# A change to a kernel

A Trainium2 kernel in Tile. Each change is traced through the code before it is run; then its result is given, and at the end why.

## The inputs

From the reference program:

~~~python
D_MODEL = 1024
BATCH = 1
SEQ = 2048
DEPTH = 2
N_A_LAYERS = DEPTH // 2
N_B_LAYERS = DEPTH - N_A_LAYERS
CHUNK = 128
A_EXPAND = 2
A_WIDTH = A_EXPAND * D_MODEL
A_GROUPS = 16
A_GROUP_DIM = A_WIDTH // A_GROUPS
HEAD_DIM = 64
N_Q_HEADS = D_MODEL // HEAD_DIM
N_KV_HEADS = max(1, N_Q_HEADS // 8)
Q_PER_KV = N_Q_HEADS // N_KV_HEADS
B_WIDTH = N_Q_HEADS * HEAD_DIM
KV_WIDTH = N_KV_HEADS * HEAD_DIM
WINDOW = 128
ROPE_THETA = 10000.0
EPS = 1e-5
kernel_name = "yoco_gmlp_swa_sink_hybrid"
_drawn_inputs = setup_inputs
def setup_inputs(seed: int = 0) -> dict:
    key = jax.random.key(seed)
    ks = jax.random.split(key, 20)
    f32 = jnp.float32
    nrm = lambda k, shp, sc: jax.random.normal(k, shp, f32) * sc
    return {
        "x": nrm(ks[0], (BATCH, SEQ, D_MODEL), 1.0),
        "a_norm_g": 1.0 + nrm(ks[1], (N_A_LAYERS, D_MODEL), 0.02),
        "a_w_in": nrm(ks[2], (N_A_LAYERS, D_MODEL, 3 * A_WIDTH), D_MODEL ** -0.5),
        "a_ln_g": 1.0 + nrm(ks[3], (N_A_LAYERS, A_WIDTH), 0.02),
        "a_ln_b": nrm(ks[4], (N_A_LAYERS, A_WIDTH), 0.02),
        "a_ws": nrm(ks[5], (N_A_LAYERS, A_GROUPS, CHUNK, CHUNK), 0.5 * CHUNK ** -0.5),
        "a_bs": 1.0 + nrm(ks[6], (N_A_LAYERS, A_GROUPS, CHUNK), 0.02),
        "a_w_out": nrm(ks[7], (N_A_LAYERS, A_WIDTH, D_MODEL), 0.5 * A_WIDTH ** -0.5),
        "kv_norm_g": 1.0 + nrm(ks[8], (D_MODEL,), 0.02),
        "w_kv": nrm(ks[9], (D_MODEL, 2 * KV_WIDTH), D_MODEL ** -0.5),
        "b_kv": nrm(ks[10], (2 * KV_WIDTH,), 0.02),
        "b_norm_g": 1.0 + nrm(ks[11], (N_B_LAYERS, D_MODEL), 0.02),
        "b_w_in": nrm(ks[12], (N_B_LAYERS, D_MODEL, 2 * B_WIDTH), D_MODEL ** -0.5),
        "b_bq": nrm(ks[13], (N_B_LAYERS, B_WIDTH), 0.02),
        "b_sinks": nrm(ks[14], (N_B_LAYERS, N_Q_HEADS), 1.0),
        "b_w_out": nrm(ks[15], (N_B_LAYERS, B_WIDTH, D_MODEL), B_WIDTH ** -0.5),
        "final_norm_g": 1.0 + nrm(ks[16], (D_MODEL,), 0.02),
    }
def setup_inputs(seed=0):
    import zlib
    import numpy as np
    out = dict(_drawn_inputs(seed))
    spreads = {}
    factors = {'a_norm_g': 5.861,
     'a_ln_g': 8.0,
     'a_ln_b': 8.0,
     'a_bs': 8.0,
     'kv_norm_g': 8.0,
     'b_kv': 4.956,
     'b_norm_g': 8.0,
     'b_bq': 8.0,
     'b_sinks': 64.0,
     'final_norm_g': 8.179}
    for name, (base, spread) in spreads.items():
        noise = np.random.default_rng([zlib.crc32(name.encode()), seed]).standard_normal(out[name].shape)
        drawn = base * np.exp(spread * noise) if base else spread * noise
        out[name] = __import__('jax').numpy.asarray(drawn.astype(out[name].dtype))
    for name, factor in factors.items():
        out[name] = (out[name] * factor).astype(out[name].dtype)
    return out
~~~

## The kernel

This version passes the check below. Lines that stand in the diff are not repeated here, as marked.

~~~python
# ... lines 1 to 3 stand in the diff
import concourse.bass as bass
import concourse.tile as tile
from concourse import mybir
from concourse._compat import with_exitstack
from concourse.masks import make_identity
F32 = mybir.dt.float32
F32R = mybir.dt.float32r
AF = mybir.ActivationFunctionType
ALU = mybir.AluOpType
P = 128
S = 2048
D = 1024
KD = D // P
TB = 512
NB = S // TB
TT = TB // P
AW = 2048
NJ = AW // P
NQ = 4
HD = 64
RING = 6
EPS = 1e-5
SC = HD ** -0.5
NEG = -3.0e38
# ... lines 28 to 33 stand in the diff
    nc = tc.nc
    V, A, G, PE = nc.vector, nc.scalar, nc.gpsimd, nc.tensor
# ... lines 36 to 42 stand in the diff
    hD = [[dram.tile([P, TB], F32, name=f"h{b}_{k}", tag=f"h{b}_{k}") for k in range(KD)] for b in range(NB)]
    rD = [dram.tile([P, TB], F32, name=f"r{b}", tag=f"r{b}") for b in range(NB)]
    wkvD = [dram.tile([P, 1024], F32, name=f"wkv{i}", tag=f"wkv{i}") for i in range(2)]
    wqgD = [dram.tile([P, 1024], F32, name=f"wqg{i}", tag=f"wqg{i}") for i in range(16)]
    def slot(dt=F32):
        return gen.tile([P, TB], dt, name="s", tag="s")
    def bank():
        return psum.tile([P, 512], F32, name="ps", tag="ps")
    ident = glob.tile([P, P], F32, name="ident")
    make_identity(nc, ident)
    ident_r = glob.tile([P, P], F32R, name="ident_r")
# ... lines 54 to 60 stand in the diff
    g_sb = glob.tile([P, 4, KD], F32, name="g_sb")
    nc.sync.dma_start(g_sb, gains)
    a_g, kv_g, b_g, f_g = (g_sb[:, i, :] for i in range(4))
    def split(hi, lo, src, lo_eng=None):
        A.copy(hi, src)
        (lo_eng or V).tensor_tensor(lo, src, hi.bitcast(F32), ALU.subtract)
    def mm3(ps, ah, al, bh, bl, first, last):
# ... lines 68 to 80 stand in the diff
    def fetch():
        if pos[0] >= len(order):
            return
        raw = wpool.tile([P, 1024], F32, name="w_raw", bufs=W_RAW_BUFS)
        nc.sync.dma_start(raw, order[pos[0]])
        wh = wpool.tile([P, 1024], F32R, name="w_hi")
        wl = wpool.tile([P, 1024], F32R, name="w_lo")
        split(wh, wl, raw)
        pos[0] += 1
        ready.append((wh, wl))
    def weights():
        while len(ready) < LOOKAHEAD:
            if pos[0] >= len(order):
                break
            fetch()
        return ready.popleft()
    def sumsq_step(acc, src):
        sq = slot()
        A.activation(sq, src, AF.Square)
        if acc is None:
# ... lines 101 to 122 stand in the diff
        ws_sb = ac.tile([P, NJ, P], F32, name="ws_sb")
        nc.sync.dma_start(ws_sb, wsT)
        G.affine_select(out=ws_sb, in_=ws_sb, pattern=[[0, NJ], [1, P]], base=0, channel_multiplier=-1,
                        compare_op=ALU.is_ge, fill=0.0)
        lngb_sb = ac.tile([P, 2, NJ], F32, name="lngb_sb")
        nc.sync.dma_start(lngb_sb, lngb)
        ln_g, ln_b = lngb_sb[:, 0, :], lngb_sb[:, 1, :]
        cb = ac.tile([P, NJ, P], F32, name="cb")
        nc.sync.dma_start(cb.rearrange("p j t -> p (j t)"), bs.partition_broadcast(P))
        def load_x(b):
            xr, acc = [], None
            for k in range(KD):
                t = slot()
                nc.sync.dma_start(t, xT[b, k])
# ... lines 137 to 144 stand in the diff
                h = xpool.tile([P, TB], F32R, name="x_hi")
                l = xpool.tile([P, TB], F32R, name="x_lo")
                split(h, l, xr[k])
                xh.append(h)
                xl.append(l)
            return xh, xl
        def make_cb():
            for q in range(4):
                ps = bank()
                PE.matmul(ps, ones, ws_sb[:, 4 * q:4 * q + 4, :], start=True, stop=True)
                for i in range(4):
                    j = 4 * q + i
                    V.scalar_tensor_tensor(cb[:, j, :], ps[:, i * P:(i + 1) * P], ln_b[:, j:j + 1], cb[:, j, :],
                                           ALU.mult, ALU.add)
        pre_jobs = [(wkv[i], wkvD[i], kv_g[:, 4 * i:4 * i + 4], 4) for i in range(2)]
        pre_jobs += [(wqg[i], wqgD[i], b_g[:, 4 * (i % 2):4 * (i % 2) + 4], 4) for i in range(8)]
        pre_jobs += [(wqg[i], wqgD[i], b_g, 8) for i in range(8, 16)]
        def prescale():
            if not pre_jobs:
                return
            src, dst, g, nk = pre_jobs.pop(0)
            w = pre.tile([P, 1024], F32, name="pw")
            nc.sync.dma_start(w, src)
            w3 = w.rearrange("p (k n) -> p k n", k=nk)
            G.tensor_tensor(w3, w3, g[:, :, None].broadcast_to([P, nk, 1024 // nk]), ALU.mult)
            nc.sync.dma_start(dst, w)
        def vphase(xh, xl):
            vt = [[None] * 4 for _ in range(TT)]
            st = [sm.tile([P, 4, 6], F32, name="bst", bufs=8) for _ in range(TT)]
            for cbk in range(4):
                pss = [bank() for _ in range(TT)]
                for u in range(4):
                    wh, wl = weights()
                    wh = wh.rearrange("p (k n) -> p k n", k=2)
                    wl = wl.rearrange("p (k n) -> p k n", k=2)
                    for t in range(TT):
                        for k2 in range(2):
# ... lines 182 to 187 stand in the diff
                    V.bn_stats(st[t][:, cbk, :], v)
                    vt[t][cbk] = v
            for t in range(TT):
                mv = sm.tile([P, 2], F32, name="mv")
                V.bn_aggr(mv, st[t])
                ve = sm.tile([P, 1], F32, name="ve")
                V.tensor_scalar(ve, mv[:, 1:2], EPS, None, ALU.add)
                rs = sm.tile([P, 1], F32, name="rs")
                G.tensor_tensor(rs, ve, neghalf, ALU.pow)
# ... lines 197 to 209 stand in the diff
            psm = bank()
            for t in range(TT):
                PE.matmul(psm[:, t * P:(t + 1) * P], vt[t][j // 4][:, (j % 4) * P:(j % 4 + 1) * P], ws_sb[:, j, :],
                          start=True, stop=True)
            sv = slot()
            V.scalar_tensor_tensor(sv.rearrange("p (c t) -> p c t", c=TT), psm.rearrange("p (c t) -> p c t", c=TT),
                                   ln_g[:, j:j + 1], cb[:, j, None, :].broadcast_to([P, TT, P]), ALU.mult, ALU.add)
            V.tensor_tensor(sv, psu, sv, ALU.mult)
            G.tensor_tensor(sv, sv, sg, ALU.mult)
            h, l = slot(F32R), slot(F32R)
            split(h, l, sv)
            yh.append(h)
            yl.append(l)
        def outproj_a(b, yh, yl):
            acc = None
# ... lines 225 to 266 stand in the diff
    nc.sync.dma_start(bq_sb, bq.partition_broadcast(P))
    bkv_sb = bc.tile([P, 256], F32, name="bkv_sb")
    nc.sync.dma_start(bkv_sb, bkv.partition_broadcast(P))
    sink_sb = bc.tile([P, 16], F32, name="sink_sb")
    nc.sync.dma_start(sink_sb, sinks.partition_broadcast(P))
    kst = bc.tile([P, 2, 2, RING, P], F32R, name="kst")
# ... lines 273 to 297 stand in the diff
        n = nt * nh * HD
        a, bb = slot()[:, :n], slot()[:, :n]
        av, bv = (z.rearrange("p (t h d) -> p t h d", t=nt, h=nh) for z in (a, bb))
        G.tensor_tensor(av, src, cs, ALU.mult)
        V.tensor_tensor(bv, src, sn, ALU.mult)
        a2, b2 = (z.rearrange("p (n f d) -> p n f d", f=2, d=32) for z in (a, bb))
        V.tensor_tensor(a2[:, :, 0, :], a2[:, :, 0, :], b2[:, :, 1, :], ALU.subtract)
        V.tensor_tensor(a2[:, :, 1, :], a2[:, :, 1, :], b2[:, :, 0, :], ALU.add)
        return a
    def natural(ps, t2, t, w2, hh, hl):
        for k in range(KD):
            wh, wl = w2[k // 4]
# ... lines 310 to 344 stand in the diff
        qs = slot()
        V.tensor_tensor(qs.rearrange("p (t n) -> p t n", t=2), ps.rearrange("p (t n) -> p t n", t=2),
# ... lines 347 to 369 stand in the diff
        if c == 0:
            band, m0, halves = slice(0, RING, RING - 1), 2, (cur, prv)
        elif cur == 0:
            band, m0, halves = slice(0, RING, RING - 1), 0, (cur, prv)
        else:
            band, m0, halves = slice(prv, cur + 1), 1, (prv, cur)
        kv = q // 2
        mask = msk[:, m0:m0 + 2, :].rearrange("p a k -> p (a k)")
        mx = sm.tile([P, 4], F32, name="mx")
        den = sm.tile([P, 4], F32, name="den")
        sp = []
        for hp in range(2):
            ps = bank()
            s = slot()
# ... lines 384 to 390 stand in the diff
                h = 2 * hp + h2
                V.tensor_tensor_reduce(s[:, h2 * 256:(h2 + 1) * 256], ps[:, h2 * 256:(h2 + 1) * 256], mask, scale=1.0,
                                       scalar=NEG, op0=ALU.add, op1=ALU.max, accum_out=mx[:, h:h + 1])
            sp.append(s)
        sk = sink_sb[:, 4 * q:4 * q + 4]
        m = sm.tile([P, 4], F32, name="m")
        V.scalar_tensor_tensor(m, mx, SC, sk, ALU.mult, ALU.max)
        nm = sm.tile([P, 4], F32, name="nm")
        V.tensor_scalar(nm, m, -1.0, None, ALU.mult)
        es = sm.tile([P, 4], F32, name="es")
        V.tensor_tensor(es, sk, m, ALU.subtract)
        A.activation(es, es, AF.Exp)
        for h in range(4):
            sh = sp[h // 2][:, (h % 2) * 256:(h % 2 + 1) * 256]
            A.activation(sh, sh, AF.Exp, bias=nm[:, h:h + 1], scale=SC, accum_out=den[:, h:h + 1])
        V.tensor_tensor(den, den, es, ALU.add)
        rd = sm.tile([P, 4], F32, name="rd")
        V.reciprocal(rd, den)
        for h in range(4):
# ... lines 410 to 428 stand in the diff
            for ck in range(2):
                w = vst[:, halves[ck], kv, par:par + 2, :].rearrange("p r d -> p (r d)")
                for x in pT[ck]:
# ... lines 432 to 506 stand in the diff
    x = f("x")[0]
    w_in, w_out = f("a_w_in")[0], f("a_w_out")[0]
    bw_in, bw_out = f("b_w_in")[0], f("b_w_out")[0]
    w_kv = f("w_kv")
    a = {}
    a["xT"] = c(x.reshape(NB, TB, KD, P).transpose(0, 2, 3, 1))
    a["wv"] = c(w_in[:, AW:2 * AW].reshape(4, 2, P, 4, 512).transpose(3, 0, 2, 1, 4)).reshape(16, P, 1024)
    ug = np.stack([w_in[:, :AW], w_in[:, 2 * AW:]])
    a["wug"] = c(ug.reshape(2, KD, P, NJ, P).transpose(3, 0, 2, 1, 4)).reshape(32, P, 1024)
    a["wao"] = c(w_out.reshape(2, 8, P, KD, P).transpose(3, 0, 2, 1, 4)).reshape(16, P, 1024)
    a["wkv"] = c(w_kv.reshape(2, 4, P, 256).transpose(0, 2, 1, 3)).reshape(2, P, 1024)
# ... lines 518 to 524 stand in the diff
    a["gains"] = c(gains.reshape(4, KD, P).transpose(2, 0, 1))
    a["lngb"] = c(np.stack([f("a_ln_g")[0], f("a_ln_b")[0]]).reshape(2, NJ, P).transpose(2, 0, 1))
    a["bq"] = c(f("b_bq")[0])
    a["bkv"] = c(f("b_kv"))
    a["sinks"] = c(f("b_sinks")[0])
    inv = np.power(np.float32(10000.0), -np.arange(0, HD, 2, dtype=np.float32) / np.float32(HD)).astype(np.float32)
    ang = np.arange(S, dtype=np.float32)[:, None] * inv[None, :]
    cs = np.stack([np.cos(ang), np.sin(ang)], axis=1).astype(np.float32)
    cs = np.concatenate([cs, cs], axis=-1)
    a["rot"] = c(cs.reshape(NB, TT, P, 2, HD).transpose(0, 2, 3, 1, 4))
    qi, kj = np.arange(P)[:, None], np.arange(P)[None, :]
    neg = np.float32(NEG)
    mc = np.where(kj <= qi, np.float32(0), neg)
    mp = np.where(kj > qi, np.float32(0), neg)
    a["masks"] = c(np.stack([mc, mp, mc, np.full((P, P), neg)], axis=1).astype(np.float32))
    return a
_INS = ["xT", "wv", "wug", "wao", "wkv", "wqg", "wbo", "wsT", "bs", "gains", "lngb", "bq", "bkv", "sinks",
        "rot", "masks"]
def build(arrays):
    import concourse.bacc as _bacc
    nc = _bacc.Bacc("TRN2", target_bir_lowering=False, num_devices=1)
    args = [nc.dram_tensor(f"in_{n}", arrays[n].shape, F32, kind="ExternalInput").ap() for n in _INS]
    args.append(nc.dram_tensor("out_T", (D, S), F32, kind="ExternalOutput").ap())
    with tile.TileContext(nc) as tc:
        trunk(tc, *args)
    return nc
def kernel(**inputs):
    from concourse.bass_utils import run_bass_kernel_spmd as _run
    arrays = _layout(inputs)
    nc = build(arrays)
    r = _run(nc, [{f"in_{n}": arrays[n] for n in _INS}], core_ids=[0])
    return np.ascontiguousarray(r.results[0]["out_T"].T).reshape(1, S, D)
~~~

## The check

Each version is built for the chip and then run in the instruction-level simulator with its race detector on. The run must end, and the outputs must be finite and agree with the reference within bounds. A version can fail by a data race, a semaphore race, a deadlock, NaN or inf, wrong values, a read of memory that it has not written, or a refusal by the build. The simulator fills memory that was never written with NaN and refuses most reads of bytes that still belong to an earlier tile. Tile gives a tile its slot at its first write; tiles of one tag take their slots in the order in which the code first writes them, while other ready work may be reordered; a deadlock over slots is found when the kernel is built. The race detector takes semaphore waits and drains, with what follows from them, as order. Queue order serves between TensorE's matmuls and transposes, except in the row-tile case below; on another engine it does not order a compute instruction's write after an earlier compute instruction's read, whatever the distance. It also counts as data races, when nothing orders them, two engines on one PSUM bank and 32-partition quadrant, reads included; two matmuls from different row tiles of one tiling mode into one bank and quadrant; and two Pool instructions in which different Q7 cores both read or both write the same 16 partitions, the cores being counted from each operand's start partition. A wait on an engine's compute instruction covers its earlier compute instructions. Most reads of SBUF or PSUM bytes last written under another tensor's name are refused, padding included.

## Change 1, to the kernel above

~~~diff
--- before.py
+++ after.py
@@ -1,3 +1,4 @@
+import heapq
 from collections import deque
 from contextlib import ExitStack
 import numpy as np
@@ -28,6 +29,12 @@
 W_RAW_BUFS = 3
 W_BUFS = 4
 LOOKAHEAD = 3
+GEN_BUFS = 40
+PIECES = "k00 k01 q00 q01 g00 q10 q11 g01 q20 q21 g10 q30 q31 g11 g20 g21 g30 g31".split()
+ATT0 = 10
+ATT_STEP = 1.7
+S_T = 3
+T_PV = 1
 @with_exitstack
 def trunk(ctx: ExitStack, tc: tile.TileContext, xT, wv, wug, wao, wkv, wqg, wbo, wsT, bs, gains, lngb,
           bq, bkv, sinks, rot, masks, out):
@@ -36,7 +43,7 @@
     glob = ctx.enter_context(tc.tile_pool(name="glob", bufs=1))
     wpool = ctx.enter_context(tc.tile_pool(name="wpool", bufs=W_BUFS))
     xpool = ctx.enter_context(tc.tile_pool(name="xpool", bufs=8))
-    gen = ctx.enter_context(tc.tile_pool(name="gen", bufs=43))
+    gen = ctx.enter_context(tc.tile_pool(name="gen", bufs=GEN_BUFS))
     sm = ctx.enter_context(tc.tile_pool(name="sm", bufs=6))
     psum = ctx.enter_context(tc.tile_pool(name="psum", bufs=8, space=bass.MemoryType.PSUM))
     dram = ctx.enter_context(tc.tile_pool(name="dram", bufs=1, space=bass.MemoryType.DRAM))
@@ -54,7 +61,7 @@
     V.tensor_copy(ident_r, ident)
     ones = glob.tile([P, P], F32, name="ones")
     V.memset(ones, 1.0)
-    inv_d = glob.tile([P, 1], F32, name="inv_d")
+    inv_d = glob.tile([P, P], F32, name="inv_d")
     V.memset(inv_d, 1.0 / D)
     neghalf = glob.tile([P, 1], F32, name="neghalf")
     V.memset(neghalf, -0.5)
@@ -68,13 +75,30 @@
         PE.matmul(ps, ah, bh, start=first, stop=False)
         PE.matmul(ps, ah, bl, start=False, stop=False)
         PE.matmul(ps, al, bh, start=False, stop=last)
+    now = [0]
+    events = []
+    def at(when, fn):
+        heapq.heappush(events, (when, len(seq), fn))
+        seq.append(0)
+    seq = []
+    def after(n, fn):
+        at(now[0] + n, fn)
+    def half():
+        now[0] += 1
+        while events and events[0][0] <= now[0]:
+            heapq.heappop(events)[2]()
     order = []
     for b in range(NB):
         order += [wv[i] for i in range(16)] + [wug[i] for i in range(32)] + [wao[i] for i in range(16)]
     for b in range(NB):
-        order += [wkvD[0], wkvD[1]]
-        for q in range(NQ):
-            order += [wqgD[2 * q], wqgD[2 * q + 1], wqgD[8 + 2 * q], wqgD[9 + 2 * q]]
+        for p in PIECES:
+            kind, i, j = p[0], int(p[1]), int(p[2])
+            if kind == "k" and j == 0:
+                order += wkvD
+            elif kind == "q" and j == 0:
+                order += wqgD[2 * i:2 * i + 2]
+            elif kind == "g":
+                order.append(wqgD[8 + 2 * i + j])
         order += [wbo[i] for i in range(8)]
     ready = deque()
     pos = [0]
@@ -101,22 +125,53 @@
             return sq
         G.tensor_tensor(acc, acc, sq, ALU.add)
         return acc
-    def rnorm(acc):
+    def rnorm(acc, done, wait=2):
+        def first():
+            ps = bank()
+            PE.matmul(ps, inv_d, acc, start=True, stop=True)
+            dg = slot()
+            d3 = dg.rearrange("p (c t) -> p c t", c=TT)
+            idb = ident[:, None, :].broadcast_to([P, TT, P])
+            V.tensor_tensor(d3, ps.rearrange("p (c t) -> p c t", c=TT), idb, ALU.mult)
+            m4 = sm.tile([P, TT], F32, name="m4")
+            V.tensor_reduce(m4, d3, mybir.AxisListType.X, ALU.add)
+            V.tensor_scalar(m4, m4, EPS, None, ALU.add)
+            r4 = sm.tile([P, TT], F32, name="r4")
+            G.tensor_tensor(r4, m4, neghalf.broadcast_to([P, TT]), ALU.pow)
+            V.tensor_tensor(d3, idb, r4[:, :, None].broadcast_to([P, TT, P]), ALU.mult)
+            def second():
+                ps2 = bank()
+                PE.matmul(ps2, ones, dg, start=True, stop=True)
+                r = slot()
+                A.copy(r, ps2)
+                done(r)
+            after(wait, second) if wait else second()
+        after(wait, first) if wait else first()
+    def proj(xh, xl):
+        wh, wl = weights()
         ps = bank()
-        for c in range(TT):
-            PE.matmul(ps[:, c:c + 1], acc[:, c * P:(c + 1) * P], inv_d, start=True, stop=True)
-        m4 = sm.tile([P, TT], F32, name="m4")
-        V.tensor_scalar(m4, ps[:, 0:TT], EPS, None, ALU.add)
-        r4 = sm.tile([P, TT], F32, name="r4")
-        G.tensor_tensor(r4, m4, neghalf.broadcast_to([P, TT]), ALU.pow)
-        dg = slot()
-        V.tensor_tensor(dg.rearrange("p (c t) -> p c t", c=TT), ident[:, None, :].broadcast_to([P, TT, P]),
-                        r4[:, :, None].broadcast_to([P, TT, P]), ALU.mult)
-        ps2 = bank()
-        PE.matmul(ps2, ones, dg, start=True, stop=True)
-        r = slot()
-        A.copy(r, ps2)
-        return r
+        for k in range(KD):
+            ks = slice(k * P, (k + 1) * P)
+            mm3(ps, wh[:, ks], wl[:, ks], xh[k], xl[k], k == 0, k == KD - 1)
+            if k % 4 == 3:
+                half()
+        return ps
+    def hn_steps(b, hh, hl):
+        box = []
+        def step(k):
+            if not box:
+                r = slot()
+                nc.sync.dma_start(r, rD[b])
+                box.append(r)
+            raw = slot()
+            nc.sync.dma_start(raw, hD[b][k])
+            G.tensor_tensor(raw, raw, box[0], ALU.mult)
+            h = xpool.tile([P, TB], F32R, name="x_hi")
+            l = xpool.tile([P, TB], F32R, name="x_lo")
+            split(h, l, raw)
+            hh.append(h)
+            hl.append(l)
+        return [lambda k=k: step(k) for k in range(KD)]
     with ExitStack() as actx:
         ac = actx.enter_context(tc.tile_pool(name="ac", bufs=1))
         pre = actx.enter_context(tc.tile_pool(name="pre", bufs=2))
@@ -137,8 +192,7 @@
                 xr.append(t)
                 acc = sumsq_step(acc, t)
             return xr, acc
-        def make_xn(xr, acc):
-            r = rnorm(acc)
+        def make_xn(xr, r):
             xh, xl = [], []
             for k in range(KD):
                 V.scalar_tensor_tensor(xr[k], xr[k], a_g[:, k:k + 1], r, ALU.mult, ALU.mult)
@@ -182,6 +236,8 @@
                             k = 2 * u + k2
                             ts = slice(t * P, (t + 1) * P)
                             mm3(pss[t], xh[k][:, ts], xl[k][:, ts], wh[:, k2, :], wl[:, k2, :], k == 0, k == KD - 1)
+                        if t % 2:
+                            half()
                 for t in range(TT):
                     v = slot()
                     A.copy(v, pss[t])
@@ -197,13 +253,6 @@
                 for cbk in range(4):
                     V.tensor_scalar(vt[t][cbk], vt[t][cbk], mv[:, 0:1], rs, ALU.subtract, ALU.mult)
             return vt
-        def proj(xh, xl):
-            wh, wl = weights()
-            ps = bank()
-            for k in range(KD):
-                ks = slice(k * P, (k + 1) * P)
-                mm3(ps, wh[:, ks], wl[:, ks], xh[k], xl[k], k == 0, k == KD - 1)
-            return ps
         def gate(j, vt, psu, psg, yh, yl):
             sg = slot()
             A.activation(sg, psg, AF.Silu)
@@ -225,42 +274,52 @@
             for n in range(KD):
                 xr = slot()
                 nc.sync.dma_start(xr, xT[b, n])
-                w2 = [weights(), weights()]
                 ps = bank()
                 for c in range(NJ):
-                    wh, wl = w2[c // 8]
+                    if c % 8 == 0:
+                        wh, wl = weights()
                     cs = slice((c % 8) * P, (c % 8 + 1) * P)
                     mm3(ps, wh[:, cs], wl[:, cs], yh[c], yl[c], c == 0, c == NJ - 1)
+                    if c % 4 == 3:
+                        half()
                 V.tensor_tensor(xr, ps, xr, ALU.add)
                 nc.sync.dma_start(hD[b][n], xr)
                 acc = sumsq_step(acc, xr)
-            r = rnorm(acc)
-            nc.sync.dma_start(rD[b], r)
+            rnorm(acc, lambda r: nc.sync.dma_start(rD[b], r), 3)
         xr, acc = load_x(0)
-        make_cb()
-        xh, xl = make_xn(xr, acc)
+        got = []
+        rnorm(acc, got.append, 0)
+        xh, xl = make_xn(xr, got.pop())
+        after(8, make_cb)
         for b in range(NB):
             vt = vphase(xh, xl)
             yh, yl = [], []
             pend = None
             for j in range(NJ):
                 psu = proj(xh, xl)
-                psg = proj(xh, xl)
                 if pend:
                     gate(*pend)
+                psg = proj(xh, xl)
                 pend = (j, vt, psu, psg, yh, yl)
                 if j % 3 == 0:
                     prescale()
-                if j == 10 and b + 1 < NB:
-                    nxt = load_x(b + 1)
+                if b + 1 < NB:
+                    if j == 9:
+                        nxt, acc = load_x(b + 1)
+                    if j == 12:
+                        rnorm(acc, got.append, 2)
             gate(*pend)
             if b + 1 < NB:
-                xh, xl = make_xn(*nxt)
+                xh, xl = make_xn(nxt, got.pop())
+            else:
+                while pre_jobs:
+                    prescale()
+                hn0 = ([], [])
+                for k, f in enumerate(hn_steps(0, *hn0)):
+                    after(k + 4, f)
             outproj_a(b, yh, yl)
-        while pre_jobs:
-            prescale()
     bc = ctx.enter_context(tc.tile_pool(name="bc", bufs=1))
-    sgp = ctx.enter_context(tc.tile_pool(name="sgp", bufs=2))
+    qp = ctx.enter_context(tc.tile_pool(name="qp", bufs=2))
     msk = bc.tile([P, 4, P], F32, name="msk")
     nc.sync.dma_start(msk, masks)
     bq_sb = bc.tile([P, D], F32, name="bq_sb")
@@ -273,25 +332,6 @@
     vst = bc.tile([P, RING, 2, 3, HD], F32R, name="vst")
     V.memset(kst[:, :, :, RING - 1, :].bitcast(F32), 0.0)
     V.memset(vst[:, RING - 1].bitcast(F32), 0.0)
-    def load_h(b):
-        raws = []
-        for k in range(KD):
-            t = slot()
-            nc.sync.dma_start(t, hD[b][k])
-            raws.append(t)
-        r = slot()
-        nc.sync.dma_start(r, rD[b])
-        return raws, r
-    def make_hn(raws, r):
-        hh, hl = [], []
-        for k in range(KD):
-            G.tensor_tensor(raws[k], raws[k], r, ALU.mult)
-            h = xpool.tile([P, TB], F32R, name="x_hi")
-            l = xpool.tile([P, TB], F32R, name="x_lo")
-            split(h, l, raws[k])
-            hh.append(h)
-            hl.append(l)
-        return hh, hl
     def rope(src, nh, t0, nt, tab):
         cs = tab[:, 0, t0:t0 + nt, None, :].broadcast_to([P, nt, nh, HD])
         sn = tab[:, 1, t0:t0 + nt, None, :].broadcast_to([P, nt, nh, HD])
@@ -310,35 +350,44 @@
             ks = slice((k % 4) * 256, (k % 4 + 1) * 256)
             ts = slice(t * P, (t + 1) * P)
             mm3(ps[:, t2 * 256:(t2 + 1) * 256], hh[k][:, ts], hl[k][:, ts], wh[:, ks], wl[:, ks], k == 0, k == KD - 1)
-    def kv_block(b, hh, hl, tab):
-        w2 = [weights(), weights()]
-        for tp in range(2):
-            ps = bank()
-            for t2 in range(2):
-                natural(ps, t2, 2 * tp + t2, w2, hh, hl)
-            kvs = slot()
-            kv3 = kvs.rearrange("p (t n) -> p t n", t=2)
-            V.tensor_tensor(kv3, ps.rearrange("p (t n) -> p t n", t=2), bkv_sb[:, None, :].broadcast_to([P, 2, 256]),
-                            ALU.add)
-            c0 = b * TT + 2 * tp
-            kr = rope(kv3[:, :, 0:P].rearrange("p t (h d) -> p t h d", h=2), 2, 2 * tp, 2, tab)
-            kr = kr.rearrange("p (t h d) -> p t h d", t=2, h=2)
+        half()
+    def kv_piece(b, tp, w2, hh, hl, tab):
+        if not w2:
+            w2.extend([weights(), weights()])
+        ps = bank()
+        for t2 in range(2):
+            natural(ps, t2, 2 * tp + t2, w2, hh, hl)
+        kvs = slot()
+        kv3 = kvs.rearrange("p (t n) -> p t n", t=2)
+        V.tensor_tensor(kv3, ps.rearrange("p (t n) -> p t n", t=2), bkv_sb[:, None, :].broadcast_to([P, 2, 256]),
+                        ALU.add)
+        c0 = b * TT + 2 * tp
+        kr = rope(kv3[:, :, 0:P].rearrange("p t (h d) -> p t h d", h=2), 2, 2 * tp, 2, tab)
+        kr = kr.rearrange("p (t h d) -> p t h d", t=2, h=2)
+        kss = []
+        for t2 in range(2):
+            sl = (c0 + t2) % RING
+            ks = slot(F32R).rearrange("p (h s r d) -> p h s r d", h=2, s=2, r=2)
+            src = kr[:, t2, :, None, :].broadcast_to([P, 2, 2, HD])
+            A.copy(ks[:, :, 0], src)
+            V.tensor_tensor(ks[:, :, 1], src, ks[:, :, 0].bitcast(F32), ALU.subtract)
+            kss.append(ks)
+            vsrc = kv3[:, t2, P:2 * P].rearrange("p (h d) -> p h d", h=2)
+            A.copy(vst[:, sl, :, 0, :], vsrc)
+            A.copy(vst[:, sl, :, 2, :], vsrc)
+            V.tensor_tensor(vst[:, sl, :, 1, :], vsrc, vst[:, sl, :, 0, :].bitcast(F32), ALU.subtract)
+        def turn():
             for t2 in range(2):
                 sl = (c0 + t2) % RING
-                ks = slot(F32R).rearrange("p (h s r d) -> p h s r d", h=2, s=2, r=2)
-                src = kr[:, t2, :, None, :].broadcast_to([P, 2, 2, HD])
-                A.copy(ks[:, :, 0], src)
-                V.tensor_tensor(ks[:, :, 1], src, ks[:, :, 0].bitcast(F32), ALU.subtract)
                 pst = bank().bitcast(F32R)
                 for i in range(4):
-                    PE.transpose(pst[:, i * P:(i + 1) * P], ks[:, i // 2, i % 2].rearrange("p r d -> p (r d)"),
+                    PE.transpose(pst[:, i * P:(i + 1) * P], kss[t2][:, i // 2, i % 2].rearrange("p r d -> p (r d)"),
                                  ident_r)
                 A.copy(kst[:, :, :, sl, :], pst.bitcast(F32).rearrange("p (h s k) -> p h s k", h=2, s=2))
-                vsrc = kv3[:, t2, P:2 * P].rearrange("p (h d) -> p h d", h=2)
-                A.copy(vst[:, sl, :, 0, :], vsrc)
-                A.copy(vst[:, sl, :, 2, :], vsrc)
-                V.tensor_tensor(vst[:, sl, :, 1, :], vsrc, vst[:, sl, :, 0, :].bitcast(F32), ALU.subtract)
-    def q_pair(b, q, tp, w2, hh, hl, qT, tab):
+        after(2, turn)
+    def q_piece(b, q, tp, w2, hh, hl, qT, tab):
+        if not w2:
+            w2.extend([weights(), weights()])
         ps = bank()
         for t2 in range(2):
             natural(ps, t2, 2 * tp + t2, w2, hh, hl)
@@ -347,23 +396,23 @@
                         bq_sb[:, None, q * 256:(q + 1) * 256].broadcast_to([P, 2, 256]), ALU.add)
         qr = rope(qs.rearrange("p (t h d) -> p t h d", t=2, h=4), 4, 2 * tp, 2, tab)
         qr = qr.rearrange("p (t h d) -> p t h d", t=2, h=4)
+        sts = []
         for t2 in range(2):
             st = slot(F32R).rearrange("p (h s d) -> p h s d", h=4, s=2)
             A.copy(st[:, :, 0, :], qr[:, t2])
             V.tensor_tensor(st[:, :, 1, :], qr[:, t2], st[:, :, 0, :].bitcast(F32), ALU.subtract)
-            pst = bank().bitcast(F32R)
-            for h in range(4):
-                PE.transpose(pst[:, h * P:(h + 1) * P], st[:, h].rearrange("p s d -> p (s d)"), ident_r)
-            t = slot(F32R)
-            A.copy(t, pst.bitcast(F32))
-            qT[2 * tp + t2] = t
-    def g_pair(i, sg, hh, hl):
-        wh, wl = weights()
-        ps = bank()
-        for k in range(KD):
-            ks = slice(k * P, (k + 1) * P)
-            mm3(ps, wh[:, ks], wl[:, ks], hh[k], hl[k], k == 0, k == KD - 1)
-        A.activation(sg[:, i, :], ps, AF.Silu)
+            sts.append(st)
+        def turn():
+            for t2 in range(2):
+                pst = bank().bitcast(F32R)
+                for h in range(4):
+                    PE.transpose(pst[:, h * P:(h + 1) * P], sts[t2][:, h].rearrange("p s d -> p (s d)"), ident_r)
+                t = slot(F32R)
+                A.copy(t, pst.bitcast(F32))
+                qT[4 * q + 2 * tp + t2] = t
+        after(2, turn)
+    def g_piece(i, sg, hh, hl):
+        A.copy(sg[:, i, :], proj(hh, hl))
     def scores(b, q, t, qT):
         c = b * TT + t
         cur, prv = c % RING, (c - 1) % RING
@@ -384,7 +433,7 @@
             for h2 in range(2):
                 h = 2 * hp + h2
                 o = ps[:, h2 * 256:(h2 + 1) * 256]
-                lq = qT[t][:, h * P:(h + 1) * P]
+                lq = qT[4 * q + t][:, h * P:(h + 1) * P]
                 PE.matmul(o, lq, kst[:, kv, 0, band, :], start=True, stop=False)
                 PE.matmul(o, lq, kst[:, kv, 1, band, :], start=False, stop=True)
             for h2 in range(2):
@@ -410,19 +459,21 @@
             sh = sp[h // 2][:, (h % 2) * 256:(h % 2 + 1) * 256]
             G.tensor_scalar(sh, sh, rd[:, h:h + 1], 1.0, ALU.mult, ALU.mult)
         return sp, halves
-    def values(b, q, t, sp, halves, sg):
-        kv = q // 2
+    def turn_p(sp):
         pT = []
         for ck in range(2):
             ps = bank()
             for h in range(4):
-                pos_ = (h % 2) * 2 + h // 2
-                PE.transpose(ps[:, pos_ * P:(pos_ + 1) * P],
+                i = (h % 2) * 2 + h // 2
+                PE.transpose(ps[:, i * P:(i + 1) * P],
                              sp[h // 2][:, (h % 2) * 256 + ck * P:(h % 2) * 256 + (ck + 1) * P], ident)
             h_, l_ = slot(F32R), slot(F32R)
             A.copy(h_, ps)
             V.tensor_tensor(l_, ps, h_.bitcast(F32), ALU.subtract)
             pT.append((h_, l_))
+        return pT
+    def values(q, t, pT, halves, o):
+        kv = q // 2
         po = bank()
         for par in range(2):
             n = 0
@@ -432,75 +483,87 @@
                     PE.matmul(po[:, par * 256:(par + 1) * 256], w, x[:, par * 256:(par + 1) * 256],
                               start=n == 0, stop=n == 3)
                     n += 1
-        o = slot()
-        A.copy(o[0:64, 0:256], po[64:128, 0:256])
-        A.copy(o[64:128, 0:256], po[0:64, 256:512])
-        V.tensor_tensor(o[0:64, 0:256], po[0:64, 0:256], o[0:64, 0:256], ALU.add)
-        V.tensor_tensor(o[64:128, 0:256], po[64:128, 256:512], o[64:128, 0:256], ALU.add)
-        sgv = sg[:, :, t * P:(t + 1) * P]
-        G.tensor_tensor(sgv, sgv, o[:, 0:256].rearrange("p (i q) -> p i q", i=2), ALU.mult)
-    def make_y(sg, yh, yl):
+        ov = o[:, :, t * P:(t + 1) * P]
+        pe, pod = (po[:, i * 256:(i + 1) * 256].rearrange("p (i q) -> p i q", i=2) for i in range(2))
+        A.copy(ov[0:64], pe[64:128])
+        A.copy(ov[64:128], pod[0:64])
+        V.tensor_tensor(ov[0:64], pe[0:64], ov[0:64], ALU.add)
+        V.tensor_tensor(ov[64:128], pod[64:128], ov[64:128], ALU.add)
+    def gated(q, o, sg, yh, yl):
+        A.activation(sg, sg, AF.Silu)
+        G.tensor_tensor(o, o, sg, ALU.mult)
         for i in range(2):
             h, l = slot(F32R), slot(F32R)
-            split(h, l, sg[:, i, :])
+            split(h, l, o[:, i, :])
             yh.append(h)
             yl.append(l)
     def outproj_b(b, yh, yl):
-        hf, acc = [], None
-        for n in range(KD):
+        hf, acc = [], [None]
+        def finish(n, ps):
             t = slot()
             nc.sync.dma_start(t, hD[b][n])
-            wh, wl = weights()
-            ps = bank()
-            for c in range(KD):
-                cs = slice(c * P, (c + 1) * P)
-                mm3(ps, wh[:, cs], wl[:, cs], yh[c], yl[c], c == 0, c == KD - 1)
             V.tensor_tensor(t, ps, t, ALU.add)
             hf.append(t)
-            acc = sumsq_step(acc, t)
-        r = rnorm(acc)
-        for n in range(KD):
-            V.scalar_tensor_tensor(hf[n], hf[n], f_g[:, n:n + 1], r, ALU.mult, ALU.mult)
-            nc.sync.dma_start(out[n * P:(n + 1) * P, b * TB:(b + 1) * TB], hf[n])
-    def q_pieces(b, q, hh, hl, qT, sg, tab):
-        box = []
-        def first():
-            box.extend([weights(), weights()])
-            q_pair(b, q, 0, box, hh, hl, qT, tab)
-        return [first, lambda: q_pair(b, q, 1, box, hh, hl, qT, tab), lambda: g_pair(0, sg, hh, hl),
-                lambda: g_pair(1, sg, hh, hl)]
-    hh, hl = make_hn(*load_h(0))
+            acc[0] = sumsq_step(acc[0], t)
+        pss = [bank() for _ in range(4)]
+        for u in range(4):
+            wh, wl = weights()
+            for n in range(4):
+                for c2 in range(2):
+                    c = 2 * u + c2
+                    cs = slice(c2 * 512 + n * P, c2 * 512 + (n + 1) * P)
+                    mm3(pss[n], wh[:, cs], wl[:, cs], yh[c], yl[c], c == 0, c == KD - 1)
+                if n % 2:
+                    half()
+        for n in range(4):
+            finish(n, pss[n])
+        for n in range(4, KD):
+            finish(n, proj(yh, yl))
+        def done(r):
+            for n in range(KD):
+                V.scalar_tensor_tensor(hf[n], hf[n], f_g[:, n:n + 1], r, ALU.mult, ALU.mult)
+                nc.sync.dma_start(out[n * P:(n + 1) * P, b * TB:(b + 1) * TB], hf[n])
+        rnorm(acc[0], done, 2 if b + 1 < NB else 0)
     for b in range(NB):
         tab = slot().rearrange("p (a t d) -> p a t d", a=2, t=TT)
         nc.sync.dma_start(tab, rot[b])
-        kv_block(b, hh, hl, tab)
-        yh, yl = [], []
-        qT, sg = {}, sgp.tile([P, 2, TB], F32, name="sg")
-        for f in q_pieces(b, 0, hh, hl, qT, sg, tab):
-            f()
-        for q in range(NQ):
-            if q + 1 < NQ:
-                qT2, sg2 = {}, sgp.tile([P, 2, TB], F32, name="sg")
-                pieces = q_pieces(b, q + 1, hh, hl, qT2, sg2, tab)
+        hh, hl = hn0
+        qT, yh, yl = {}, [], []
+        os_, sgs = {}, {}
+        kvw, qw = [], {q: [] for q in range(NQ)}
+        h0 = now[0]
+        def attend(i, b=b, qT=qT, os_=os_, sgs=sgs, yh=yh, yl=yl):
+            q, t = divmod(i, TT)
+            if t == 0:
+                os_[q] = qp.tile([P, 2, TB], F32, name="o")
+            sp, halves = scores(b, q, t, qT)
+            def second():
+                pT = turn_p(sp)
+                def third():
+                    values(q, t, pT, halves, os_[q])
+                    if t == TT - 1:
+                        gated(q, os_[q], sgs[q], yh, yl)
+                after(T_PV, third)
+            after(S_T, second)
+        for i in range(16):
+            at(h0 + ATT0 + int(i * ATT_STEP), lambda i=i, f=attend: f(i))
+        if b + 1 < NB:
+            hn0 = ([], [])
+            for k, f in enumerate(hn_steps(b + 1, *hn0)):
+                at(h0 + 37 + k, f)
+        for p in PIECES:
+            kind, i, j = p[0], int(p[1]), int(p[2])
+            if kind == "k":
+                kv_piece(b, j, kvw, hh, hl, tab)
+            elif kind == "q":
+                q_piece(b, i, j, qw[i], hh, hl, qT, tab)
             else:
-                pieces = []
-                if b + 1 < NB:
-                    nxt = load_h(b + 1)
-            prev = None
-            for t in range(TT):
-                s = scores(b, q, t, qT)
-                if pieces:
-                    pieces.pop(0)()
-                if prev:
-                    values(b, q, t - 1, *prev, sg)
-                prev = s
-            values(b, q, TT - 1, *prev, sg)
-            make_y(sg, yh, yl)
-            if q + 1 < NQ:
-                qT, sg = qT2, sg2
-        if b + 1 < NB:
-            hh, hl = make_hn(*nxt)
+                if j == 0:
+                    sgs[i] = qp.tile([P, 2, TB], F32, name="sg")
+                g_piece(j, sgs[i], hh, hl)
         outproj_b(b, yh, yl)
+    while events:
+        half()
 def _layout(i):
     f = lambda n: np.asarray(i[n], np.float32) if np.asarray(i[n]).dtype == np.float32 else np.asarray(i[n])
     c = np.ascontiguousarray
@@ -518,7 +581,9 @@
     wq = c(bw_in[:, :D].reshape(2, 4, P, 4, 256).transpose(3, 0, 2, 1, 4)).reshape(8, P, 1024)
     wg = c(bw_in[:, D:].reshape(KD, P, KD, P).transpose(2, 1, 0, 3)).reshape(8, P, 1024)
     a["wqg"] = np.concatenate([wq, wg])
-    a["wbo"] = c(bw_out.reshape(KD, P, KD, P).transpose(2, 1, 0, 3)).reshape(8, P, 1024)
+    wo1 = c(bw_out[:, :512].reshape(4, 2, P, 512).transpose(0, 2, 1, 3)).reshape(4, P, 1024)
+    wo2 = c(bw_out[:, 512:].reshape(KD, P, 4, P).transpose(2, 1, 0, 3)).reshape(4, P, 1024)
+    a["wbo"] = np.concatenate([wo1, wo2])
     a["wsT"] = c(f("a_ws")[0].transpose(2, 0, 1))
     a["bs"] = c(f("a_bs")[0].reshape(-1))
     gains = np.stack([f("a_norm_g")[0], f("kv_norm_g"), f("b_norm_g")[0], f("final_norm_g")])
~~~

### Trace

1. Hunks in order.
- Constants: `GEN_BUFS = 40` (was 43), `PIECES`, `ATT0`, `ATT_STEP`, `S_T`, `T_PV`.
- `inv_d` grows to [P, P].
- A tracing-time clock: `at`, `after`, `half`, with a heap of closures. The weight order follows `PIECES`.
- `rnorm` becomes two deferred stages and forms its sum with a full matmul and a diagonal reduction. `proj` moves out and ticks twice. `hn_steps` replaces `load_h`/`make_hn`.
- Phase A: ticks in `vphase` and `outproj_a`; `make_cb` deferred; norm of the next block issued from j = 12.
- Phase B: `sgp` becomes `qp` (tags `o` and `sg`, two slots each). `turn_p`, `values` and `gated` are scheduled by clock; `kv_piece`, `q_piece`, `g_piece` and `outproj_b` are called in the order of the code and tick it.
- `_layout`: first half of `wbo` regrouped.

2. `rnorm` values. `PE.matmul(ps, inv_d, acc)` puts column means of `acc` on all partitions; multiplying by `idb` and reducing along X leaves the mean of token c*128+p on partition p in `m4[:, c]`. GpSimd then works only on SBUF (`m4`, `neghalf`), so the Trainium skill's ban on GpSimd in PSUM is met. VectorE reads one PSUM input and one SBUF input. The second matmul by `ones` broadcasts `dg`. Correct.

3. Phase A clock. `rnorm(acc, got.append, 0)` runs at once, so `got.pop()` finds its item. For later blocks, `rnorm` at j = 12 fires at +2 and +4; each j gives four ticks, so both stages are traced during j = 13 and `got.pop()` after the loop succeeds. `make_cb` at tick 8 falls at the end of the first `cbk` of `vphase`, before any `gate` reads `cb`. `pss` holds 4 banks and `make_cb` takes 4 more in turn. Closed.

4. Do 40 `s` slots close a cycle in phase A? Before gate 13 the holders are 26 y halves, 4 `vt`, 8 `xr` and `r`: 39. With `sg` that is 40, and `sv` waits. The matmuls of `psm` for gates 13, 14 and 15 need no gen slot and may go ahead. Banks held then are psu13, psu14, psm13, psg14, psu15, psm14, psg15 and psm15: eight, which fits. They release four `vt`. Before gate 15 the count is 30 + 9 = 39, but `make_xn` writes `xr` in place and its outputs go to `xpool`, whose old readers are finished, so `xr` can be released first. No cycle is shown, though the margin is thin and rests on reordering.

5. SBUF in phase B, per partition: wpool 45056, xpool 32768, gen 81920, glob about 2208, bc 2048+4096+1024+64+12288+9216 = 28736, qp 16384, sm about 2880. The sum is 209952, against about 208 KiB. It fits as far as the printed tiles show.

6. `outproj_b` layout. For `wo1` row u, the columns are c2*512 + n for c = 2u + c2, which matches `slice(c2 * 512 + n * P, ...)`. For `wo2` the old order over k remains and `proj` consumes it with `yh`, `yl`. Weight order: k pulls 2, q pulls 2 per q at j = 0, g pulls 1 each; `order` is built from the same list. Closed.

7. Phase B clock, relative to `h0`. `natural` ends with one `half()` after its loop and is called twice per `kv_piece` or `q_piece`; `proj` ticks at k = 3 and k = 7. So every piece costs two ticks, and piece n ends at 2n. Ends: k00 2, k01 4, q00 6, q01 8, g00 10, q10 12, q11 14, g01 16, q20 18, q21 20, g10 22, q30 24, q31 26, g11 28, g20 30, g21 32, g30 34, g31 36.

8. Is `qT` filled before `scores`? Turns come two ticks after their piece: q00 at 8, q01 at 10, q10 at 14, q11 at 16, q20 at 20, q21 at 22, q30 at 26, q31 at 28. Attends at 10 + int(1.7 i): i = 0 at 10, 2 at 13, 4 at 16, 6 at 20, 8 at 23, 10 at 27, 12 at 30, 14 at 33. Each follows its turn. `kst` turns are at 4 and 6, before 10. Closed.

9. Is `sgs[q]` whole before `gated`? `second` comes at +3 (`S_T`), `third` at +1 more (`T_PV`), and `gated` runs in the third for t = 3.
- q = 0: i = 3 at 15, third at 19; g00 and g01 ended by 16. Good.
- q = 1: i = 7 at 10 + int(11.9) = 21, second at 24, third at 25. `sgs[1]` exists, since g10 began after tick 20, and `sg[:, 0, :]` was copied after tick 22. But g11 is the fourteenth piece, begins after tick 26 and copies after tick 28. Tick 25 is the first `half()` inside q31.
So `gated(1)` traces `A.activation(sg, sg, AF.Silu)` over all of [P, 2, TB] while `sg[:, 1, :]` has no writer yet.

10. Might something delay the third, or write that half by another route? `half` pops every event with time at most `now`, and no event function calls `half`. The only writer of that half is `A.copy(sg[:, i, :], proj(hh, hl))` with i = 1, traced later. Tile takes its dependencies in traced order, so the later copy waits for the Silu instead of feeding it. In block 0 this tile is the second of tag `sg`, so it has the other of the two slots from `sgs[0]`; nothing under this pool's name has written its second half. The space may have belonged to phase A's `ac`/`pre` tiles, or to nothing. Either way the read is of unwritten or foreign bytes.

11. q = 2: i = 11 at 10 + 18 = 28, second at 31, third at 32. Tick 32 is the second `half()` inside g21's `proj`, before `A.copy` is traced, so `gated(2)` has the same fault. q = 3: i = 15 at 35, third at 39; g31 ended at 36. Good.

12. `yh` order in `outproj_b`: u = 0 from tick 36 needs `yh[0:2]`; u = 3 starts after tick 42 and needs `yh[6:8]`, filled at 39. Closed. `hn_steps` at 37 to 44 follow the last piece's read of `xpool`. Closed.

13. Weighing. The early `gated(1)` is certain on every schedule because it is fixed while tracing; it meets a half of `sg` nobody has written. A slot cycle at build (step 4) would come sooner but was not found. If the bytes happen to be fresh they are NaN fill, still a read of memory never written. Forecast: the first block of phase B fails on the read of `sgs[1][:, 1, :]`.

Verdict before the run: it reads memory that it has not written, or goes out of bounds (chance of passing: 4 in 100).

### Result

The version read memory that it had not written, or went out of bounds.

~~~text
RuntimeError: Attempt to read data for sbuf tensor sg_11371 (id: 1610) accessed memory that's partially uninitialized
~~~

## Trying a fix

Steps 9 to 11 found this fault. The message's `sg_11371`, partially uninitialized, is an `sg` tile whose second half `gated` reads before `g11` or `g21` has written it; the message does not say which. Both halves must be traced before `gated(1)` and `gated(2)`.

~~~diff
--- before.py
+++ after.py
@@ -31,7 +31,7 @@
 LOOKAHEAD = 3
 GEN_BUFS = 40
-PIECES = "k00 k01 q00 q01 g00 q10 q11 g01 q20 q21 g10 q30 q31 g11 g20 g21 g30 g31".split()
+PIECES = "k00 k01 q00 q01 g00 q10 q11 g01 q20 q21 g10 g11 q30 q31 g20 g21 g30 g31".split()
 ATT0 = 10
-ATT_STEP = 1.7
+ATT_STEP = 1.8
 S_T = 3
 T_PV = 1
~~~

Now `g11` ends at 24 and `gated(1)` comes at 26; `g21` ends at 32 and `gated(2)` comes at 33. The turns of `q30` and `q31`, at 28 and 30, precede attends 12 and 14 at 31 and 35. `gated(3)`, at 41 at the latest, precedes u = 3 after tick 42. Query pairs stay adjacent, so four weight slots suffice. The risk is a later fault that this early stop hid, such as wrong values. Chance of passing: 86 in 100.

The patched version passed the check.

The pass confirms that the new order and spacing put both halves of `sg` before `gated(1)` and `gated(2)`; no run tested the two lines apart, and the patched version was not run on a chip. The patch cures the fault and adds no ordering beyond the true one, that the Silu waits for the copies of both halves. It spaces the attends by 1.8 ticks in place of 1.7, so the last one comes at 37 and not at 35. Nothing ties `gated` to its pieces: for q = 2 the margin is one tick, 32 against 33. A count of finished parts in `third` and the piece loop would mend that.

## Why change 1 failed

Tile takes dependencies in traced order, so a producer traced after its consumer becomes a later write, not its source. Before the change, program order protected the read: the pieces of a quad, both `g_pair` calls included, had all been called before its first `values`, and the Silu was taken half by half from PSUM. The change moved the consumer to the attention clock and left the producers to `PIECES`.

A chip would be harmed: by the code's order, stale bytes are gated into the output and the real half lands afterwards (not run).

The trace in hindsight. The forecast named the right kind of fault and the right tile tag; the message does not name the block or the quad. Step 9 decided it, with step 10 showing that no other writer exists; step 11's q = 2 case recounts to 28, 31, 32 and holds. Step 4's slot count stays as it was argued, by reordering, but the failing version did build and run up to the read, and the patched version keeps `GEN_BUFS = 40` and passes. Step 5's sum recounts to 209952 bytes but rests on the printed tiles only. In the patched version `gated(2)` comes at tick 33, after the copy of `g21`, so the second case is mended as well.

To carry over. When calls are fired by a tracing-time clock, compute the tick of each consumer against the tick at which its last producer is traced, for every group and not only the first and last. Here q = 0 and q = 3 were sound while q = 1 and q = 2 were not.
